# A change to a kernel

A Trainium2 kernel in raw Bass. Each change is traced through the code before it is run; then its result is given, and at the end why.

## The inputs

From the reference program:

~~~python
D_MODEL = 1024
BATCH = 1
SEQ = 1024
DEPTH = 1
D_FF = 2816
GLA_HEADS = 4
GLA_DK = D_MODEL // 2
GLA_DV = D_MODEL
GLA_HK = GLA_DK // GLA_HEADS
GLA_HV = GLA_DV // GLA_HEADS
GLA_GATE_RANK = 16
GLA_GATE_NORMALIZER = 16.0
GLA_CHUNK = 64
CONV_DIM = D_MODEL
CONV_WIDTH = 31
SPLIT_SIZES = (GLA_DK, GLA_DK, GLA_DV, GLA_GATE_RANK, GLA_DV, 2 * CONV_DIM, 2 * D_MODEL)
SPLIT_POINTS = tuple(int(s) for s in np.cumsum(SPLIT_SIZES)[:-1])
MIX_IN_WIDTH = int(sum(SPLIT_SIZES))
EPS = 1e-6
kernel_name = "hybrid_gla_conformer_conv_macaron"
_drawn_inputs = setup_inputs
def setup_inputs(seed: int = 0) -> dict:
    key = jax.random.key(seed)
    ks = jax.random.split(key, 24)
    f32 = jnp.float32
    L = DEPTH
    def nrm(k, shape, scale):
        return jax.random.normal(k, shape, f32) * scale
    def gain(k, shape):
        return 1.0 + 0.05 * jax.random.normal(k, shape, f32)
    return {
        "x": jax.random.normal(ks[0], (BATCH, SEQ, D_MODEL), f32),
        "ffn1_pre_g": gain(ks[1], (L, D_MODEL)),
        "ffn1_w_in": nrm(ks[2], (L, D_MODEL, 2 * D_FF), D_MODEL ** -0.5),
        "ffn1_w_out": nrm(ks[3], (L, D_FF, D_MODEL), D_FF ** -0.5),
        "ffn1_post_g": gain(ks[4], (L, D_MODEL)),
        "mix_pre_g": gain(ks[5], (L, D_MODEL)),
        "w_mix_in": nrm(ks[6], (L, D_MODEL, MIX_IN_WIDTH), D_MODEL ** -0.5),
        "gla_w_gate_up": nrm(ks[7], (L, GLA_GATE_RANK, GLA_DK), GLA_GATE_RANK ** -0.5),
        "gla_b_gate": nrm(ks[8], (L, GLA_DK), 0.1),
        "gla_norm_g": gain(ks[9], (L, GLA_HV)),
        "gla_w_proj": nrm(ks[10], (L, GLA_DV, D_MODEL), GLA_DV ** -0.5),
        "conv_dw_w": nrm(ks[11], (L, CONV_WIDTH, CONV_DIM), CONV_WIDTH ** -0.5),
        "conv_dw_b": nrm(ks[12], (L, CONV_DIM), 0.02),
        "conv_ln_g": gain(ks[13], (L, CONV_DIM)),
        "conv_ln_b": nrm(ks[14], (L, CONV_DIM), 0.02),
        "conv_w_proj": nrm(ks[15], (L, CONV_DIM, D_MODEL), CONV_DIM ** -0.5),
        "w_mix_out": nrm(ks[16], (L, D_MODEL, D_MODEL), D_MODEL ** -0.5),
        "mix_post_g": gain(ks[17], (L, D_MODEL)),
        "ffn2_pre_g": gain(ks[18], (L, D_MODEL)),
        "ffn2_w_in": nrm(ks[19], (L, D_MODEL, 2 * D_FF), D_MODEL ** -0.5),
        "ffn2_w_out": nrm(ks[20], (L, D_FF, D_MODEL), D_FF ** -0.5),
        "ffn2_post_g": gain(ks[21], (L, D_MODEL)),
    }
def setup_inputs(seed=0):
    import zlib
    import numpy as np
    out = dict(_drawn_inputs(seed))
    spreads = {}
    factors = {'conv_dw_b': 2.878, 'conv_ln_b': 5.617, 'ffn2_post_g': 3.473}
    for name, (base, spread) in spreads.items():
        noise = np.random.default_rng([zlib.crc32(name.encode()), seed]).standard_normal(out[name].shape)
        drawn = base * np.exp(spread * noise) if base else spread * noise
        out[name] = __import__('jax').numpy.asarray(drawn.astype(out[name].dtype))
    for name, factor in factors.items():
        out[name] = (out[name] * factor).astype(out[name].dtype)
    return out
~~~

## The kernel

This version passes the check below. Parts that the changes do not touch are left out, as marked.

~~~python
import concourse.bass as bass
from concourse import mybir
from contextlib import ExitStack
D, SEQ, DFF = 1024, 1024, 2816
HEADS, DK, DV, RANK = 4, 128, 256, 16
TAPS = 31
EPS = 1e-6
P = 128
KT = D // P
TT = SEQ // P
HALF = SEQ // 2
FB = DFF // P
# ... lines 13 to 23 left out
NP = len(PAIRS)
MIX_FORM = {"P1": "A11", "P2": "A12", "P6": "S2", "P5": "S1", "P7": "S3", "P4": "A22", "P3": "S4"}
# ... lines 26 to 30 left out
S_GP = S_G7 + 1
S_CP = S_GP + 4
# ... lines 33 to 37 left out
U_CP = U_GP + 8
U_END = U_CP + 8
# ... lines 40 to 42 left out
G_LN = G_HEAD + 16 * HEADS
G_CP = G_LN + 4
# ... lines 45 to 63 left out
def tile_done(s):
    if s < S_PAIR:
        return s + 1
    if s < S_B:
        return S_PAIR + form_at(s - S_PAIR, "P3") + 1
    return S_PAIR + 7 * NP + s - S_B + 1
# ... lines 70 to 73 left out
def place(s):
    return s % 2 if s < S_PAIR else (s + 1) % 2
# ... lines 76 to 78 left out
def made(j, name):
    at = form_at(j, name)
    first = 5 + 7 * (NP - 2)
    if first <= at < first + 7:
        at = first + LAST.index(name)
# ... lines 84 to 114 left out
def conv_at(c, w, half=0):
# ... lines 116 to 118 left out
PRODUCTS = {"P1": ("A11", "B11", "X"), "P2": ("A12", "B21", "X"), "P3": ("S4", "B22", "W"), "P4": ("A22", "T4", "X"),
# ... lines 120 to 139 left out
NM = FB // 2
OUT_ORDER = ("P1", "P6", "P5", "P7", "P4", "P3", "P2")
# ... lines 142 to 146 left out
TAIL = {"P2": 4}
DRAINED = {"P1": 0, "P6": 4, "P5": 8, "P7": 12, "P4": 20, "P3": 24, "P2": 28}
# ... lines 149 to 174 left out
def summed(n, l):
    name, m = out_step(l)
    return N_TSUM * n + NM * SUMMED.index(name) + m + 1
def whole_steps(l):
    return sum(1 for x in range(l) if x % NM < NM - TAIL.get(OUT_ORDER[x // NM], 1))
CPLACE = [0, 1, 2, 5, 6, 7, 3, 4]
# ... lines 181 to 187 stand in the diff
    return tiles.index((q, t)) + 1
XT_FILLS = ("B11", "B21", "B12", "B22", "T2", "T1", "T3", "T4")
XT_SUMS = ("T1", "T2", "T3", "T4")
XT_PIECE = {"B12": 0, "T3": 0, "B21": 1, "T4": 1, "B11": 2, "T1": 2, "B22": 3, "T2": 3}
FRONT_W2 = ("S2", "S1", "A11", "A12", "S3", "S4", "A22")
# ... lines 193 to 197 left out
def build(nc, x, ffn1_w_in, ffn1_w_out, ffn1_post_g, w_mix_in, gla_w_gate_up, gla_w_proj, conv_w_proj,
          w_mix_out, mix_post_g, ffn2_pre_g, ffn2_w_in, ffn2_w_out, ffn2_post_g, xt_c_in, cols_c, taps_c,
          ident_c, masks_c, out):
    F32, FR, U8 = mybir.dt.float32, mybir.dt.float32r, mybir.dt.uint8
# ... lines 202 to 208 left out
    o1v, o2v, omv = ktiles(ffn1_w_out), ktiles(ffn2_w_out), ktiles(w_mix_out)
# ... lines 210 to 221 left out
    with ctx:
        BASE = -(-nc.sbuf_base // 32) * 32
        def at(name, kb, shape, dt=F32):
            return nc.alloc_sbuf_tensor_at(name, shape, dt, offset=BASE + int(kb * 1024))
        XH = at("XH", 0, [P, KT, SEQ], FR)
        XL = at("XL", 32, [P, KT, SEQ], FR)
        w_raw = at("w_raw", 64, [P, 2, KT, 256])
# ... lines 229 to 235 stand in the diff
        sq_x = at("sq_x", 160, [P, 4, HALF])
        s_x = at("s_x", 176, [P, 2, HALF])
        XN0 = at("XN0", 64, [P, 4, HALF])
# ... lines 239 to 254 stand in the diff
        pw = at("pw", 48, [P, 2, 2, KT, P])
        ws = at("ws", 80, [P, 7, 2, 4, P], FR)
# ... lines 257 to 265 left out
        B12 = at("B12_out", 64, [P, NM, HALF])
# ... lines 267 to 299 left out
        gt = at("gt", 184, [P, 2, 2, 512])
        mt = at("mt", 192.25, [P, 2, 2, 512])
# ... lines 302 to 312 left out
        PU = nc.alloc_psum_tensor("PU", [P, 2, 2, 512], F32)
        PG = nc.alloc_psum_tensor("PG", [P, 2, 1024], F32)
        GL, CACC = PG[:, 0, :], PG[:, 1, :]
        BANK = {"X": [PU[:, p, 0, :] for p in range(2)], "Y": [PU[:, p, 1, :] for p in range(2)],
# ... lines 317 to 327 stand in the diff
            return {"A11": pw[:, par, 0, 0:4, :], "A12": pw[:, par, 0, 4:8, :],
                    "S3": pw[:, par, 1, 0:4, :], "A21": pw[:, par, 1, 0:4, :], "A22": pw[:, par, 1, 4:8, :]}[name]
        def mix_source(j, name):
            raw = w_raw[:, (S_PAIR + j) % 2, :, :]
            if name in ("S1", "S2", "S4"):
# ... lines 333 to 338 stand in the diff
        def mixed(j):
            return tmx[(j + 1) % 2]
        def norm_place(form):
            places = {"B11": XN0[:, :, :], "B12": XN[:, 0, :, :], "B22": XN[:, 1, :, :]}
            return places[form] if form in places else XT[:, XT_PIECE[form], :, :]
        def gate_place(e, half):
            return sq[:, half, :].rearrange("p (a t) -> p a t", a=2) if e == 1 else gt[:, half, :, :]
        def sem(name):
            return ctx.enter_context(nc.semaphore(name))
# ... lines 348 to 359 stand in the diff
        p1_taken, taken, gated0, gated1 = sem("p1_taken"), sem("taken"), sem("gated0"), sem("gated1")
# ... lines 361 to 369 left out
        xt_in = [[sem(f"xt_in{half}{i}") for i in range(len(c))] for half, c in enumerate(XT_PARTS)]
# ... lines 371 to 392 left out
        ot_lo, ct_lo, c_early, c_late, c_sum = [sem(n) for n in ("ot_lo", "ct_lo", "c_early", "c_late", "c_sum")]
# ... lines 394 to 399 stand in the diff
        y_done, y_drained = sem("y_done"), sem("y_drained")
        out_stored = sem("out_stored")
        block = ctx.enter_context(nc.Block())
        @block.sync
        def _(sp):
            def raw(s, par, parts):
                if s < 2:
                    sp.wait_ge(t_sum, 3 * NM)
                else:
                    sp.wait_ge(w_lo, raw_free(s - 2))
# ... lines 410 to 416 left out
                             (w_raw[:, par, 4:8, 0:P], va[:, 4:8, ds(ca, P)])])
# ... lines 418 to 427 stand in the diff
            def store_x(q, dst, done, t):
                sp.wait_ge(x_new, 8 * q + t + 1)
                sp.dma_start(dst[:, t, :], FACC[:, t * D:(t + 1) * D]).then_inc(done[t], 16)
# ... lines 431 to 675 left out
            for i in range(4):
                for half in range(2):
# ... lines 678 to 680 left out
                    else:
                        sp.wait_ge(mm_t, n - 1)
                    gates(n, 1)
                    sp.dma_start(mt[:, half, :, :],
                                 m_d[2 * i:2 * i + 2, :, half * HALF:(half + 1) * HALF].rearrange("a p t -> p a t"))\
                        .then_inc(mt_full[half], 16)
# ... lines 687 to 709 stand in the diff
            up_raw(1, w2v, 1)
# ... lines 711 to 720 left out
        def _(pe):
            def dense(dst, hi, lo, xh, xl, ks=range(KT), ready=None, halfway=None):
                for n, k in enumerate(ks):
                    if halfway and n == KT // 2:
                        halfway()
                    if ready and n in ready:
                        pe.wait_ge(*ready[n])
# ... lines 728 to 731 left out
            def unit(u, p, s, half, nblk, ready=None, ks=range(KT), halfway=None, between=None):
# ... lines 733 to 739 left out
                for b in range(nblk):
                    if b and between:
                        between()
                    col = slice(b * P, (b + 1) * P)
# ... lines 744 to 746 left out
            def rank_unit(u, half, ready):
# ... lines 748 to 756 left out
                col = slice(P, 2 * P)
# ... lines 758 to 773 left out
            def mix_product(j, name):
# ... lines 775 to 783 left out
                if name in ("P1", "P2") and j < 2:
                    pe.wait_ge(unit_free[p], U_B // 2)
# ... lines 786 to 793 left out
                else:
                    pe.wait_ge(m_copy, 3 * j + ("P6", "P7", "P4").index(name) + 1)
                dst = PU[:, p, 0 if name in ("P1", "P6", "P7", "P4") else 1, :]
                first, final = name in ("P1", "P2", "P5"), name in ("P2", "P3", "P4")
                for k in range(4):
                    pe.matmul(dst, form[:, 0, k, :], hi[:, k, :], start=first and k == 0, stop=False, skip_group_check=True)
                    pe.matmul(dst, form[:, 0, k, :], lo[:, k, :], start=False, stop=False, skip_group_check=True)
                    last = pe.matmul(dst, form[:, 1, k, :], hi[:, k, :], start=False, stop=final and k == 3,
                                     skip_group_check=True)
# ... lines 803 to 840 stand in the diff
                for fp in fps:
                    if n // 2 + fp // 2:
# ... lines 843 to 855 left out
            def product(n, name, j, par, slot=None, fills=None):
                form, xform, bank = PRODUCTS[name]
# ... lines 858 to 899 left out
            def x_transposes(n, form):
                tile0 = {"B11": 0, "B21": 0, "B12": 4, "B22": 4, "T1": 0, "T2": 4, "T3": 4, "T4": 0}[form]
                f0 = {"B11": 0, "B21": 4, "B12": 0, "B22": 4, "T1": 0, "T2": 4, "T3": 0, "T4": 4}[form]
# ... lines 903 to 909 stand in the diff
                    r = fills_of(n, form) + k
# ... lines 911 to 1006 left out
            def out_phase(n):
                def block(dst, s, t, first, final):
                    tok = slice(t * P, (t + 1) * P)
                    pe.matmul(dst, f_h[s][:, 0, tok], f_h[s][:, 1, :], start=first, stop=False)
                    pe.matmul(dst, f_h[s][:, 0, tok], f_l[s][:, 1, :], start=False, stop=False)
                    return pe.matmul(dst, f_l[s][:, 0, tok], f_h[s][:, 1, :], start=False, stop=final)
                def bank_free(q, t):
                    if q == 0:
                        pe.wait_ge(taken, T_BASE[n + 1] - (7, 7, 3, 0)[t])
                    elif q == 1:
                        pe.wait_ge(taken, T_BASE[n + 1])
                    else:
                        before = OUT_ORDER[q - 2]
                        pe.wait_ge(o_drained, N_DRAIN * n + DRAINED[before] + (2 * t + 2 if before == "P7" else t + 1))
                for l in range(N_L):
                    name, m = out_step(l)
                    q, s = l // NM, l % SETS
                    banks = (XB, YB)[q % 2]
                    tail = TAIL.get(name, 1)
# ... lines 1026 to 1168 left out
            def gp_part(half, b, ks, order=None):
                tok = slice(half * HALF, (half + 1) * HALF)
                col = slice(b * P, (b + 1) * P)
# ... lines 1172 to 1221 left out
            for i in range(4):
                for half in range(2):
                    ready = {n: (ct_lo, 8 * half + n + 1) for n in range(KT)} if i == 0 else None
# ... lines 1225 to 1228 left out
        @block.scalar
        def _(act):
            A = act.activation
            def hi(s, used, nblk=2):
                act.wait_ge(raw_full[s % 2], 32 * (s // 2 + 1))
# ... lines 1234 to 1253 stand in the diff
            def square(t, kind, junk):
# ... lines 1255 to 1268 left out
            def square_early(n, q, t):
                act.wait_ge(o_drained, N_DRAIN * n + DRAINED["P3"] + t - 3)
                half_square(t, 1, q, 2, 24 + t % 4)
            def square1(t, q, *ready):
                act.wait_ge(*ready)
                if t >= 4:
                    act.wait_ge(rs1, 8 * q + t - 3)
                square(t, 0, junk[q])
# ... lines 1277 to 1492 left out
            def s2(t):
                square2(t, 8, junk[0])
# ... lines 1495 to 1742 left out
            for k in range(KT):
                if k < KT - 1:
                    act.wait_ge(scaled, k + 1)
# ... lines 1746 to 1750 left out
            for half in range(2):
                act.wait_ge(unit_done, U_CP - 1 + half)
                for k in CT_KS:
                    act.wait_ge(c_act, k + 1)
                    A(XH[:, k, half * HALF:(half + 1) * HALF], CB[:, CPLACE[k], half * HALF:(half + 1) * HALF],
                      ACT.Copy).then_inc(xt_hi, 1)
                store_m(3, half)
            for i in range(4):
# ... lines 1759 to 1785 stand in the diff
            for t in range(4, TT):
                s1_late(1, 2, t)
        @block.vector
        def _(dve):
            TT_, STT, TS = dve.tensor_tensor, dve.scalar_tensor_tensor, dve.tensor_scalar
            posts = [0]
            def post(t, q):
                q0 = 8 * q
                f = FACC[:, t * D:(t + 1) * D]
                dve.wait_ge(rs1, q0 + t + 1)
                dve.wait_ge(x_full[t % 3], 16 * ((3, 3, 2)[t % 3] * (q0 // 8) + t // 3 + 1))
                res = xt_c[q][:, :] if t % 3 == 2 else xt[:, t % 3, :]
                r = st[:, 4 + t % 4:5 + t % 4]
                if t in POOL_TILES:
                    dve.wait_ge(pre_mul, multiplied(q, t))
                    STT(f, f, r, res, ALU.mult, ALU.add).then_inc(x_new, 1)
                    return
                dve.wait_ge(gb_full, 2 * q0 + 16)
                posts[0] += 1
                STT(f, f, r, gB[q][:, :], ALU.mult, ALU.mult).then_inc(post_a, 1)
                dve.wait_ge(post_a, posts[0])
                TT_(f, f, res, ALU.add).then_inc(x_new, 1)
# ... lines 1808 to 1816 left out
            def post_halves(t, q):
# ... lines 1818 to 1822 left out
                STT(f, f, st[:, 4 + t % 4:5 + t % 4], res, ALU.mult, ALU.add).then_inc(x_new, 1)
            def fill(banks, free, gain, half, hi0, fps=range(4)):
                for fp in fps:
                    for fi in range(2):
                        f = 2 * fp + fi
                        dve.wait_ge(xt_hi, hi0 + 8 * half + f + 1)
                        last = STT(XL[:, f, half * HALF:(half + 1) * HALF], banks(fp % 2, fi),
                                   cols[:, gain + f:gain + f + 1], XH[:, f, half * HALF:(half + 1) * HALF],
                                   ALU.mult, ALU.subtract)
                    last.then_inc(free[fp % 2], 1)
            def u_fill(gain, half, hi0, fps=range(4)):
# ... lines 1834 to 1844 stand in the diff
                dve.wait_ge(gain_in, 16)
                dve.wait_ge(x_stored[t], 32)
                STT(f, f, st[:, 20 + t % 4:21 + t % 4], gP[:, :], ALU.mult, ALU.mult).then_inc(xn_ready, 1)
            def quarter(t, part):
                return FACC[:, t * D + part * HALF:t * D + (part + 1) * HALF]
# ... lines 1850 to 1858 left out
            def x_rest(n, form, ks=range(4)):
                for k in ks:
                    dve.wait_ge(x_hi, N_X * n + 4 * FILLS.index(form) + k + 1)
                    hi, lo = XF[form]
                    TT_(lo[:, k, :], TB[form][k], hi[:, k, :], ALU.subtract).then_inc(x_lo, 1)
            def sums(n, j, par, pairs):
                a11, a12, a21, a22 = (form_source(f, par) for f in ("A11", "A12", "S3", "A22"))
                s1, s2, s4 = (form_source(f, par) for f in ("S1", "S2", "S4"))
# ... lines 1867 to 1881 left out
            def take(n, j, par, name):
                front = isinstance(j, int) and j < 2
                c11, c21 = (u3, sb1) if front else (sb1, u3)
# ... lines 1885 to 1913 left out
            index = {}
# ... lines 1915 to 2009 left out
            def drain(n, name, t):
                q, base = OUT_ORDER.index(name), N_DRAIN * n
                bank = (XB, YB)[q % 2][t]
                c11, c12, c22, c21 = out_tile(t, 0, 1), out_tile(t, 1, 1), out_tile(t, 1, 0), out_tile(t, 0, 0)
# ... lines 2014 to 2065 left out
            def xsq_add(half, k):
# ... lines 2067 to 2069 left out
                first = sq_x[:, (KT * half) % 4, :] if k == 1 else s_x[:, half, :]
# ... lines 2071 to 2099 left out
            def xt_sum(form):
                t1, t2, t3, t4 = (XT[:, XT_PIECE[f], :, :] for f in ("T1", "T2", "T3", "T4"))
# ... lines 2102 to 2236 left out
            t0, t1 = tf
# ... lines 2238 to 2539 left out
            TS(st[:, 0:TT], PG[:, 0, 0:TT], EPS, None, ALU.add).then_inc(g_free[0], 1)
# ... lines 2541 to 2547 left out
            for k in range(KT):
                TT_(c_tile(k), c_tile(k), PG[:, 1, :], ALU.mult).then_inc(scaled if k < KT - 1 else g_free[1], 1)
            gated(3, 0)
            for half in range(2):
                for n, k in enumerate(CT_KS):
                    tok = slice(half * HALF, (half + 1) * HALF)
                    dve.wait_ge(xt_hi, 32 + 8 * half + n + 1)
# ... lines 2555 to 2561 stand in the diff
                    dve.wait_ge(gt_full[half], 48 + 16 * (i + 1))
# ... lines 2563 to 2585 stand in the diff
            drain(1, "P2", 0), gain_half(4, 2, 0)
            for t in range(1, 4):
                drain(1, "P2", t), post_halves(3 + t, 2), gain_half(4 + t, 2, 0)
            post_halves(7, 2)
        @block.gpsimd
        def _(pool):
            PT, PS = pool.tensor_tensor, pool.tensor_scalar
            def lo(s, nblk=2):
                pool.wait_ge(w_hi, tile_done(s))
                c = slice(0, nblk * P)
                PT(w_l[:, place(s), :, c], w_raw[:, s % 2, :, c], w_h[:, place(s), :, c], ALU.subtract).then_inc(w_lo, 1)
            def form_rest(n, name, j, par, slot=None):
                pool.wait_ge(form_hi, forms_done(n, j, name))
                i = SLOTS.index(slot or name)
                PT(ws[:, i, 1, :, :], form_source(name, par), ws[:, i, 0, :, :], ALU.subtract).then_inc(form_lo, 1)
# ... lines 2601 to 2623 left out
            def form_sums(j, par):
                a11, a12, a21, a22 = (form_source(f, par) for f in ("A11", "A12", "S3", "A22"))
                s1, s2, s4 = (form_source(f, par) for f in ("S1", "S2", "S4"))
# ... lines 2627 to 2644 left out
            def hidden_phase(n):
# ... lines 2646 to 2651 left out
                    form_rest(n, name, 3, 1)
                with pool.Fori(2, FB // 2) as i:
# ... lines 2654 to 2663 stand in the diff
                pool.wait_ge(pow_in, pows)
                PT(dst, src, half_c[:, 0:n], ALU.pow).then_inc(done, 1)
            def rs(kind, t, q0, pows):
                j = t % 4
                if kind == 1:
                    if t >= 4:
                        pool.wait_ge(x_new, q0 + t - 3)
                    pool.wait_ge(sq1, q0 + t + 1)
                    m = 1.0 if q0 == 8 else 4.0
                    rstd(st[:, j:j + 1], st[:, 4 + j:5 + j], 1, m / D, pows, rs1, m * EPS)
                    if t in POOL_TILES:
                        f = FACC[:, t * D:(t + 1) * D]
                        pool.wait_ge(gb_full, 2 * q0 + 16)
                        PT(f, f, gB[q0 // 8][:, :], ALU.mult).then_inc(pre_mul, 1)
                else:
                    if q0 != 8 and t >= 4:
                        pool.wait_ge(xn_ready, q0 - 8 + t - 3)
                    pool.wait_ge(sq2, q0 - 8 + t + 1)
                    rstd(st[:, 12 + j:13 + j], st[:, 20 + j:21 + j], 1, 1.0 / D, pows, rs2)
            def rs_early(t, q):
                j = 24 + t % 4
                pool.wait_ge(sq_half, 4 * (q // 2) + t - 3)
                PS(st[:, j:j + 1], st[:, j:j + 1], 1.0, 4.0 * EPS, ALU.mult, ALU.add).then_inc(half_eps, 1)
            def rs_late(t, q, pows):
# ... lines 2688 to 2690 left out
                pool.wait_ge(sq1, 8 * q + t + 1)
                pool.nop(nofuse=True)
# ... lines 2693 to 2706 stand in the diff
            pool.wait_ge(const_set, 3)
            hidden_phase(0)
            for t in range(4):
                rs(1, t, 0, t + 1)
            rs(2, 0, 8, 5)
            pool.wait_ge(w_hi, tile_done(0))
# ... lines 2713 to 2718 left out
            PT(w_l[:, par, :, P:2 * P], w_raw[:, par, :, P:2 * P], w_h[:, par, :, P:2 * P], ALU.subtract).then_inc(w_lo, 1)
# ... lines 2720 to 2736 left out
            def mix_sum(j, name):
# ... lines 2738 to 2742 left out
                a11, a12, a21, a22 = (mix_source(j, f) for f in ("A11", "A12", "A21", "A22"))
                s1, s2, s4 = (mix_source(j, f) for f in ("S1", "S2", "S4"))
# ... lines 2745 to 2838 left out
            for n, k in enumerate(range(OT_EARLY, KT)):
                for half in range(2):
                    tok = slice(half * HALF, (half + 1) * HALF)
                    pool.wait_ge(xt_hi, 16 + 2 * OT_EARLY + 2 * n + half + 1)
                    PT(XL[:, k, tok], og[:, k % 2, tok], XH[:, k, tok], ALU.subtract).then_inc(ot_lo, 1)
            vrf = vr[:, :, :].rearrange("p a n -> p (a n)")
            pool.wait_ge(c_early, 16 * (KT - 2))
            for k in range(1, KT - 2):
                if k > 1:
                    pool.wait_ge(c_sum, k - 1)
                PT(vrf, CB[:, CPLACE[0], :] if k == 1 else vrf, CB[:, CPLACE[k], :], ALU.add).then_inc(c_sum, 1)
# ... lines 2850 to 2852 left out
            PT(st[:, 8:8 + TT], st[:, 0:TT], half_c[:, :], ALU.pow).then_inc(rs_ready, 1)
            lo(S_CP)
# ... lines 2855 to 2867 stand in the diff
            for t in range(4):
                rs(1, t, 16, 40 + t + 1)
# ... lines 2870 to 2899 left out
~~~

## The check

Each version is built for the chip and then run in the instruction-level simulator with its race detector on. The run must end, and the outputs must be finite and agree with the reference within bounds. A version can fail by a data race, a semaphore race, a deadlock, NaN or inf, wrong values, a read of memory that it has not written, or a refusal by the build. The simulator fills memory that was never written with NaN and refuses most reads of bytes that still belong to an earlier tile.

## Change 1, to the kernel above

~~~diff
--- before.py
+++ after.py
@@ -181,7 +181,15 @@
 GP_KS = list(range(KT))
 OT_EARLY = KT - 2
 CT_KS = [7, 3, 0, 1, 2, 4, 5, 6]
-OUT_KS = [0, 5, 1, 2, 3, 4, 6, 7]
+N_M = 4 * len(OUT_ORDER)
+M_TAIL = {"P2": 2}
+M_STEP_0, W_SUM_0 = KT - 1, KT - 1
+def m_set(l):
+    return (4, 5, 2, 3)[l] if l < 4 else l % 4
+def m_drained(name, t):
+    return DRAINED[name] + (2 * t + 2 if name == "P7" else t + 1)
+def s_made(name, m):
+    return {"S1": 2 * m + 1, "S2": 2 * m + 2, "S3": 9 + m, "S4": 13 + m}[name]
 POOL_TILES = (1, 3, 5)
 def multiplied(q, t):
     tiles = [(a, b) for a in range(3) for b in POOL_TILES if b < 4 or a == 1]
@@ -229,7 +237,12 @@
         w_h = at("w_h", 80, [P, 2, KT, 256], FR)
         w_l = at("w_l", 96, [P, 2, KT, 256], FR)
         FACC = at("FACC", 112, [P, TT * D])
-        HW = [at(f"HW{half}", kb, [P, KT, 2, HALF], FR) for half, kb in enumerate((112, 144))]
+        HR = at("HR", 144, [P, 2, KT, HALF])
+        HS = at("HS", 0, [P, 4, 4, HALF])
+        WQ = {f: at(f"W{f}", kb, [P, 4, HALF]) for f, kb in {"B11": 112, "B12": 120, "B22": 176, "B21": 208}.items()}
+        WT = at("WT", 80, [P, 3, 4, HALF])
+        m_h = [at(f"m_h{s}", kb, [P, 2, HALF], FR) for s, kb in enumerate((192.25, 200.25, 64, 72, 128, 136))]
+        m_l = [at(f"m_l{s}", kb, [P, 2, HALF], FR) for s, kb in enumerate((196.25, 108, 68, 76, 132, 140))]
         XT = at("XT", 112, [P, 4, 4, HALF])
         XN = at("XN", 32, [P, 2, 4, HALF])
         E = at("E_front", 100, [P, 2, HALF])
@@ -239,16 +252,12 @@
         W0 = at("W0", 72, [P, 2, KT, P])
         diag_x = at("diag_x", 180, [P, 2, HALF])
         x_row = at("x_row", 168, [P, 2, HALF])
-        o_raw = at("o_raw", 176, [P, 2, D])
-        o_h = [at(f"o_h{k}", kb, [P, D], FR) for k, kb in enumerate((72, 0, 8, 16, 24, 64, 192.25, 200.25))]
-        o_l = [at(f"o_l{k}", kb, [P, D], FR) for k, kb in enumerate((76, 4, 12, 20, 28, 68, 196.25, 108))]
         xt = at("xt", 184, [P, 2, D])
         gB = [at(f"gB{n}", kb, [P, D]) for n, kb in enumerate((192, 32, 192))]
         junk_xl = at("junk_xl", 32, [P, KT, 2, HALF])
         junk = [junk_xl[:, 0:2, 1, :]] + [at(f"junk{n}", kb, [P, 2, HALF])[:, :, :] for n, kb in ((1, 36), (2, 196))]
         xt_c = [at(f"xt_c{n}", kb, [P, D]) for n, kb in enumerate((200.25, 40, 200.25))]
         gP = at("gP", 44, [P, D])
-        hf = at("hf", 200.25, [P, 2, 512])
         XF = {f: (at(f"{f}h", kb, [P, 4, HALF], FR), at(f"{f}l", kb + 8, [P, 4, HALF], FR))
               for f, kb in {"B21": 0, "B22": 16, "T3": 32, "T1": 64, "B11": 144, "T2": 160, "T4": 176}.items()}
         XF["B12"] = (at("B12h", 176, [P, 4, HALF], FR), at("B12l", 184, [P, 4, HALF], FR))
@@ -317,11 +326,8 @@
                 "Z": [PG[:, p, 0:512] for p in range(2)], "W": [PG[:, p, 512:1024] for p in range(2)]}
         TB = {f: [BANK["Z"][0], BANK["W"][0], BANK["X"][0], BANK["Y"][0]] if f in ("T3", "T4") else
               [BANK["Z"][0], BANK["W"][0], BANK["W"][1], BANK["Y"][1]] for f in FILLS}
-        OUTB = [[PG[:, 0, 0:512], PG[:, 0, 512:1024]], [PG[:, 1, 0:512], PG[:, 1, 512:1024]],
-                [PU[:, 0, 0, :], PU[:, 0, 1, :]], [PU[:, 1, 0, :], PU[:, 1, 1, :]]]
         XB = [PU[:, 0, 0, :], PU[:, 0, 1, :], PU[:, 1, 1, :], PU[:, 1, 0, :]]
         YB = [PG[:, 0, 0:512], PG[:, 0, 512:1024], PG[:, 1, 0:512], PG[:, 1, 512:1024]]
-        MIXB = [OUTB[0], OUTB[1], OUTB[3], OUTB[2]]
         def form_source(name, par):
             if name in ("S1", "S2", "S4"):
                 return s_sum[:, ("S1", "S2", "S4").index(name), :, :]
@@ -333,6 +339,20 @@
                 return ms[:, ("S1", "S2", "S4").index(name), :, :]
             f, k = {"A11": (0, 0), "A12": (0, 4), "A21": (P, 0), "S3": (P, 0), "A22": (P, 4)}[name]
             return raw[:, k:k + 4, f:f + P]
+        def m_hidden(l):
+            m = l % 4
+            name = OUT_ORDER[l // 4]
+            if name in ("P1", "P2"):
+                return HR[:, 1, m + (4 if name == "P2" else 0), :]
+            if name == "P4":
+                return HR[:, 0, 4 + m, :]
+            return HS[:, int(MIX_FORM[name][1]) - 1, m, :]
+        def m_weights(l):
+            m = l % 4
+            name = OUT_ORDER[l // 4]
+            if name in ("P1", "P2", "P3"):
+                return WQ[PRODUCTS[name][1]][:, m, :]
+            return WT[:, {"P5": 0, "P6": 1, "P7": 2, "P4": 0}[name], m, :]
         def quadrant(x, name):
             k, half = 4 * (int(name[1]) - 1), int(name[2]) - 1
             return x[:, k:k + 4, half * HALF:(half + 1) * HALF]
@@ -348,12 +368,12 @@
         raw_full = [sem("raw_full0"), sem("raw_full1")]
         w_hi, w_lo = sem("w_hi"), sem("w_lo")
         o_full = [sem("o_full0"), sem("o_full1")]
-        o_hi, o_lo = sem("o_hi"), sem("o_lo")
+        m_hi, mw_lo = sem("m_hi"), sem("mw_lo")
         unit_done = sem("unit_done")
         unit_free = [sem("unit_free0"), sem("unit_free1")]
         g_done = sem("g_done")
         g_free = [sem("g_free0"), sem("g_free1")]
-        h_hi, h_lo = sem("h_hi"), sem("h_lo")
+        hs_sum, mh_lo = sem("hs_sum"), sem("mh_lo")
         gate_full = [sem("gate_full0"), sem("gate_full1")]
         up_full = [sem("up_full0"), sem("up_full1")]
         form_sum, form_hi, form_lo, p_done = sem("form_sum"), sem("form_hi"), sem("form_lo"), sem("p_done")
@@ -394,6 +414,9 @@
         m_ready, centred, sq_ready, sq_sum, rs_ready, diag_ready, scaled, c_act, mm_t = [sem(n) for n in (
             "m_ready", "centred", "sq_ready", "sq_sum", "rs_ready", "diag_ready", "scaled", "c_act", "mm_t")]
         second_full = [sem("second_full0"), sem("second_full1")]
+        m_step, wt_sum = scaled, c_sum
+        quarter_full = {"B11": (o_full[0], 16), "B12": (o_full[1], 16), "B22": (second_full[0], 32),
+                        "B21": (second_full[1], 32)}
         gt_full = [sem("gt_full0"), sem("gt_full1")]
         mt_full = [sem("mt_full0"), sem("mt_full1")]
         m_stored = [sem("m_stored0"), sem("m_stored1")]
@@ -418,10 +441,9 @@
             def wide(s, par, va, ca):
                 raw(s, par, [(w_raw[:, par, 0:4, :], va[:, 0:4, ds(ca, 2 * P)]),
                              (w_raw[:, par, 4:8, :], va[:, 4:8, ds(ca, 2 * P)])])
-            def oraw(n):
-                if n >= 2:
-                    sp.wait_ge(o_lo, n - 1)
-                sp.dma_start(o_raw[:, n % 2, :], omv[:, OUT_KS[n], :]).then_inc(o_full[n % 2], 16)
+            def out_quarter(form):
+                k, c = 4 * (int(form[1]) - 1), HALF * (int(form[2]) - 1)
+                sp.dma_start(WQ[form][:, :, :], omv[:, k:k + 4, c:c + HALF]).then_inc(quarter_full[form][0], 16)
             def residual(q, src, t):
                 buf = xt_c[q][:, :] if t % 3 == 2 else xt[:, t % 3, :]
                 sp.dma_start(buf, src[:, t, :]).then_inc(x_full[t % 3], 16)
@@ -687,23 +709,18 @@
                 s = S_CP + i + 1
                 if i == 0:
                     sp.wait_ge(sq_sum, KT - 1)
-                    oraw(0)
-                    oraw(1)
+                    out_quarter("B11")
                 elif i < 3:
                     wide(s, s % 2, wcv, (i + 1) * 2 * P)
-            oraw(2)
+                    out_quarter("B12" if i == 1 else "B22")
+            out_quarter("B21")
             sp.wait_ge(mm_t, 7)
             residual(1, x1_d, 0)
             sp.wait_ge(mm_t, 8)
-            oraw(3)
             post_gain(1, mix_post_g)
-            oraw(4)
             residual(1, x1_d, 1)
-            oraw(5)
             residual(1, x1_d, 2)
-            oraw(6)
             pre_gain(ffn2_pre_g)
-            oraw(7)
             gate_raw(0, w2v, 0)
             up_raw(0, w2v, 0)
             gate_raw(1, w2v, 1)
@@ -803,38 +820,42 @@
                 last.then_inc(m_done, 1)
             def g_wait(p, n):
                 pe.wait_ge(g_free[p], n)
-            def mix_block(half, t, c, ks):
-                dst = MIXB[t][c]
-                tok = slice(t * P, (t + 1) * P)
-                col = slice(c * 512, (c + 1) * 512)
-                for k in ks:
-                    x = HW[half]
-                    pe.matmul(dst, x[:, k, 0, tok], o_h[k][:, col], start=(k == 0), stop=False)
-                    pe.matmul(dst, x[:, k, 0, tok], o_l[k][:, col], start=False, stop=False)
-                    last = pe.matmul(dst, x[:, k, 1, tok], o_h[k][:, col], start=False, stop=(k == KT - 1))
-                return last
             def mix_out():
-                for p in range(2):
-                    g_wait(p, G_CP // 2)
-                for n, k in enumerate(OUT_KS):
-                    pe.wait_ge(h_lo, 2 * (k // 2) + 1)
-                    pe.wait_ge(o_lo, n + 1)
-                    if k == KT - 1:
-                        break
-                    if k < KT - 2:
-                        for t in (0, 1, 3, 2) if k == 0 else range(4):
-                            if k == 0 and t >= 2:
-                                pe.wait_ge(unit_free[3 - t], U_END // 2)
-                            for c in range(2):
-                                mix_block(0, t, c, (k,))
-                for t in range(4):
-                    for c in range(2):
-                        mix_block(0, t, c, (KT - 2, KT - 1)).then_inc(y_done, 1)
-                pe.wait_ge(h_lo, KT)
-                for t in range(4):
-                    for c in range(2):
-                        pe.wait_ge(y_drained, 2 * t + c + 1)
-                        mix_block(1, t, c, range(KT)).then_inc(y_done, 1)
+                def block(dst, s, t, first, final):
+                    tok = slice(t * P, (t + 1) * P)
+                    pe.matmul(dst, m_h[s][:, 0, tok], m_h[s][:, 1, :], start=first, stop=False)
+                    pe.matmul(dst, m_h[s][:, 0, tok], m_l[s][:, 1, :], start=False, stop=False)
+                    return pe.matmul(dst, m_l[s][:, 0, tok], m_h[s][:, 1, :], start=False, stop=final)
+                def bank_free(q, t):
+                    if q == 0:
+                        g_wait(t // 2, G_CP // 2)
+                    elif q == 1:
+                        pe.wait_ge(unit_free[t // 2], U_END // 2)
+                    else:
+                        pe.wait_ge(y_drained, m_drained(OUT_ORDER[q - 2], t))
+                def ready(l):
+                    pe.wait_ge(mh_lo, l + 1)
+                    pe.wait_ge(mw_lo, l + 1)
+                for l in range(N_M):
+                    q, m = l // 4, l % 4
+                    banks, tail = (YB, XB)[q % 2], M_TAIL.get(OUT_ORDER[q], 1)
+                    if 4 - tail <= m < 3:
+                        continue
+                    if m < 3:
+                        ready(l)
+                    for t in range(4):
+                        if m == 0:
+                            bank_free(q, t)
+                        if m < 3:
+                            last = block(banks[t], m_set(l), t, m == 0, False)
+                            continue
+                        for x in range(l - tail + 1, l + 1):
+                            if t == 0:
+                                ready(x)
+                            last = block(banks[t], m_set(x), t, False, x == l)
+                        last.then_inc(y_done, 1)
+                    if m < 3:
+                        last.then_inc(m_step, 1)
             def transposes(banks, free, done, n, p0, half, fps):
                 if fps[0] == 0:
                     pe.wait_ge(xn_ready, p0 - 8 + 4 * half + 4)
@@ -903,7 +924,7 @@
                 ready = {"B11": (xn_ready, 12), "B12": (xn_ready, 16), "T1": (t12_sum, 4),
                          "T2": (t12_sum, 8), "T3": (t34_sum, 4), "T4": (t34_sum, 8)}
                 if form in ("B11", "B21"):
-                    pe.wait_ge(y_drained, 14 if form == "B11" else 16)
+                    pe.wait_ge(y_drained, m_drained("P2", 1 if form == "B11" else 3))
                 if form in ready:
                     pe.wait_ge(*ready[form])
                 for k in range(4):
@@ -1234,20 +1255,28 @@
                 if used is not None:
                     act.wait_ge(unit_done, used)
                 A(w_h[:, place(s), :, 0:nblk * P], w_raw[:, s % 2, :, 0:nblk * P], ACT.Copy).then_inc(w_hi, 1)
-            def ohi(n):
-                k = OUT_KS[n]
-                act.wait_ge(o_full[n % 2], 16 * (n // 2 + 1))
-                if k == 0:
-                    act.wait_ge(w_lo, tile_done(S_CP + 2))
-                elif k == 5:
+            def out_hi(l):
+                name, m, s = OUT_ORDER[l // 4], l % 4, m_set(l)
+                if name == "P1":
+                    act.wait_ge(mm_t, 4)
+                elif name in ("P4", "P2"):
+                    act.wait_ge(mm_t, 8)
+                else:
+                    act.wait_ge(hs_sum, s_made(MIX_FORM[name], m))
+                if name in ("P1", "P2", "P3"):
+                    act.wait_ge(*quarter_full[PRODUCTS[name][1]])
+                else:
+                    act.wait_ge(wt_sum, W_SUM_0 + {"P6": 2, "P5": 1, "P7": 3, "P4": 4}[name])
+                if l in (2, 3):
                     act.wait_ge(w_lo, tile_done(S_CP + 3))
-                elif k == 6:
+                elif l in (4, 5):
                     act.wait_ge(mm_t, 8)
-                elif k == 7:
-                    act.wait_ge(h_lo, 8)
-                else:
-                    act.wait_ge(unit_done, U_END)
-                A(o_h[k][:, :], o_raw[:, n % 2, :], ACT.Copy).then_inc(o_hi, 1)
+                elif l > 5 and m == 3:
+                    act.wait_ge(y_done, 4 * (l // 4 - 1) + 4)
+                elif l > 5:
+                    act.wait_ge(m_step, M_STEP_0 + 3 * (l // 4 - 1) + m + 1)
+                A(m_h[s][:, 0, :], m_hidden(l), ACT.Copy)
+                A(m_h[s][:, 1, :], m_weights(l), ACT.Copy).then_inc(m_hi, 1)
             def facc(t):
                 return FACC[:, t * D:(t + 1) * D]
             squares = [0, 0, 0]
@@ -1759,27 +1788,19 @@
                 s = S_CP + i + 1
                 if i < 3:
                     hi(s, U_CP + 2 * i)
-                if i == 0:
-                    act.wait_ge(ct_lo, 2 * KT)
-                elif i == 3:
-                    ohi(0)
-                    ohi(1)
-                for half in range(2):
-                    act.wait_ge(mm_t, 2 * i + half + 1)
-                    A(HW[half][:, 2 * i:2 * i + 2, 0, :], hf[:, :, :], ACT.Copy).then_inc(h_hi, 1)
-            for n in range(2, KT):
-                ohi(n)
+            for l in range(24):
+                out_hi(l)
             def s1(t):
-                square1(t, 1, y_drained, 2 * t + 2)
+                square1(t, 1, y_drained, m_drained("P2" if t > 3 else "P4", t % 4))
             def s2(t):
                 square2(t, 16, junk[1])
-            s1(0), s1(1), s2(0), s1(2), s2(1), s1(3), s2(2), s2(3)
+            s1(0), s1(1), out_hi(24), s1(2), out_hi(25), s1(3), s2(0), out_hi(26), s2(1), out_hi(27), s2(2), s2(3)
             front_forms(1, 0, 6)
-            s1(4), s2(4), s1(5), s2(5), s1(6)
+            s1(4), s1(5)
             x_fill(1, "B11")
-            s1(7)
+            s2(4), s1(6)
             x_fill(1, "B21")
-            s2(6), s2(7)
+            s2(5), s1(7), s2(6), s2(7)
             front_rest(1)
             hidden_phase(1)
             out_phase(1, 2)
@@ -1834,11 +1855,50 @@
                 fill(lambda p, b: PU[:, p, b, :], unit_free, gain, half, hi0, fps)
             def g_fill(gain, half, hi0):
                 fill(lambda p, b: PG[:, p, b * 512:(b + 1) * 512], g_free, gain, half, hi0)
-            def mix_drain(half, t):
-                for c in range(2):
-                    dve.wait_ge(y_done, 8 * half + 2 * t + c + 1)
-                    f = (4 * half + t) * D + c * 512
-                    dve.tensor_copy(FACC[:, f:f + 512], MIXB[t][c]).then_inc(y_drained, 1)
+            def out_lo(l):
+                s = m_set(l)
+                dve.wait_ge(m_hi, l + 1)
+                TT_(m_l[s][:, 0, :], m_hidden(l), m_h[s][:, 0, :], ALU.subtract).then_inc(mh_lo, 1)
+            def weight_sum(n):
+                b11, b12, b21, b22 = (WQ[f][:, :, :] for f in ("B11", "B12", "B21", "B22"))
+                t1, t2, t3 = (WT[:, x, :, :] for x in range(3))
+                dst, x, y = ((t1, b12, b11), (t2, b22, t1), (t3, b22, b12), (t1, b21, t2))[n]
+                for form in (("B11", "B12"), ("B22",), (), ("B21",))[n]:
+                    dve.wait_ge(*quarter_full[form])
+                if n == 0:
+                    dve.wait_ge(unit_done, U_END)
+                elif n == 1:
+                    dve.wait_ge(wt_sum, W_SUM_0 + 1)
+                elif n == 3:
+                    dve.wait_ge(mw_lo, 12)
+                    dve.wait_ge(wt_sum, W_SUM_0 + 2)
+                TT_(dst, x, y, ALU.subtract).then_inc(wt_sum, 1)
+            def mix_drain(name, t):
+                q = OUT_ORDER.index(name)
+                bank = (YB, XB)[q % 2][t]
+                place = lambda c, half: FACC[:, (4 * half + t) * D + c * 512:(4 * half + t) * D + c * 512 + 512]
+                c11, c12, c22, c21 = place(0, 1), place(1, 1), place(1, 0), place(0, 0)
+                dve.wait_ge(y_done, 4 * q + t + 1)
+                if name == "P1":
+                    op = dve.tensor_copy(c11, bank)
+                elif name == "P6":
+                    dve.wait_ge(y_drained, m_drained("P1", t))
+                    op = TT_(c21, bank, c11, ALU.add)
+                elif name == "P5":
+                    dve.wait_ge(y_drained, m_drained("P6", t))
+                    op = TT_(c12, bank, c21, ALU.add)
+                elif name == "P7":
+                    dve.wait_ge(y_drained, m_drained("P5", t))
+                    TT_(c22, bank, c12, ALU.add).then_inc(y_drained, 1)
+                    op = TT_(c21, bank, c21, ALU.add)
+                elif name == "P4":
+                    dve.wait_ge(y_drained, m_drained("P7", t))
+                    op = TT_(c21, bank, c21, ALU.add)
+                elif name == "P3":
+                    op = TT_(c12, bank, c12, ALU.add)
+                else:
+                    op = TT_(c11, bank, c11, ALU.add)
+                op.then_inc(y_drained, 1)
             def pre(t):
                 f = FACC[:, t * D:(t + 1) * D]
                 dve.wait_ge(rs2, 8 + t + 1)
@@ -2555,7 +2615,11 @@
                     TT_(XL[:, k, tok], CB[:, CPLACE[k], tok], XH[:, k, tok], ALU.subtract).then_inc(ct_lo, 1)
                 if half == 0:
                     gated(3, 1)
+            dve.wait_ge(ct_lo, 2 * KT)
             for i in range(4):
+                if i == 3:
+                    for l in range(4):
+                        out_lo(l)
                 for half in range(2):
                     n = 2 * i + half
                     dve.wait_ge(unit_done, U_CP + n + 1)
@@ -2563,23 +2627,29 @@
                     TT_(gt[:, half, :, :], PU[:, half, :, :], gt[:, half, :, :], ALU.mult).then_inc(unit_free[half], 1)
                     dve.wait_ge(unit_free[half], U_CP // 2 + i + 1)
                     dve.wait_ge(mt_full[half], 16 * (i + 1))
-                    TT_(hf[:, :, :], gt[:, half, :, :], mt[:, half, :, :], ALU.add).then_inc(mm_t, 1)
-                    dve.wait_ge(h_hi, n + 1)
-                    k = slice(2 * i, 2 * i + 2)
-                    TT_(HW[half][:, k, 1, :], hf[:, :, :], HW[half][:, k, 0, :], ALU.subtract).then_inc(h_lo, 1)
+                    TT_(HR[:, half, 2 * i:2 * i + 2, :], gt[:, half, :, :], mt[:, half, :, :], ALU.add).then_inc(mm_t, 1)
+            weight_sum(0)
+            weight_sum(1)
+            for l in range(4, 24):
+                out_lo(l)
+                if l == 4:
+                    weight_sum(2)
+                elif l == 13:
+                    weight_sum(3)
+                if l in (6, 10, 14, 18, 22):
+                    for t in range(4):
+                        mix_drain(OUT_ORDER[(l - 6) // 4], t)
+            post(0, 1), out_lo(24), out_lo(25), post(1, 1), pre(0), out_lo(26), post(2, 1), pre(1)
             for t in range(4):
-                mix_drain(0, t)
-            post(0, 1), post(1, 1), pre(0), post(2, 1), pre(1), post(3, 1), pre(2), pre(3)
-            mix_drain(1, 0), post(4, 1)
-            mix_drain(1, 1), pre(4), post(5, 1)
-            mix_drain(1, 2), pre(5)
-            mix_drain(1, 3)
+                mix_drain("P3", t)
+            out_lo(27), post(3, 1), pre(2), pre(3)
+            for t in range(4):
+                mix_drain("P2", t)
+            post(4, 1)
             x_rest(1, "B11")
-            post(6, 1)
+            post(5, 1), pre(4)
             x_rest(1, "B21")
-            pre(6)
-            post(7, 1)
-            pre(7)
+            post(6, 1), pre(5), post(7, 1), pre(6), pre(7)
             front_rest(1)
             hidden_phase(1)
             out_phase(1, 2)
@@ -2654,10 +2724,22 @@
                     for a in range(2):
                         for name in SLOTS:
                             form_rest(n, name, 2 * i + a, a)
-            def olo(n):
-                k = OUT_KS[n]
-                pool.wait_ge(o_hi, n + 1)
-                PT(o_l[k][:, :], o_raw[:, n % 2, :], o_h[k][:, :], ALU.subtract).then_inc(o_lo, 1)
+            def out_lo(l):
+                s = m_set(l)
+                pool.wait_ge(m_hi, l + 1)
+                PT(m_l[s][:, 1, :], m_weights(l), m_h[s][:, 1, :], ALU.subtract).then_inc(mw_lo, 1)
+            def hidden_sum(name, m):
+                a11, a12, a21, a22 = HR[:, 1, m, :], HR[:, 1, 4 + m, :], HR[:, 0, m, :], HR[:, 0, 4 + m, :]
+                s1, s2, s3, s4 = (HS[:, x, m, :] for x in range(4))
+                dst, x, y, op = {"S1": (s1, a21, a22, ALU.add), "S2": (s2, s1, a11, ALU.subtract),
+                                 "S3": (s3, a11, a21, ALU.subtract), "S4": (s4, a12, s2, ALU.subtract)}[name]
+                if name == "S1":
+                    pool.wait_ge(mm_t, 8)
+                elif name == "S2":
+                    pool.wait_ge(hs_sum, s_made("S1", m))
+                elif name == "S4":
+                    pool.wait_ge(hs_sum, s_made("S2", m))
+                PT(dst, x, y, op).then_inc(hs_sum, 1)
             def rstd(src, dst, n, scale, pows, done, eps=EPS):
                 pool.nop(nofuse=True)
                 PS(src, src, scale, eps, ALU.mult, ALU.add).then_inc(pow_in, 1)
@@ -2693,14 +2775,6 @@
                 PT(st[:, j:j + 1], st[:, j:j + 1], st[:, 24 + j:25 + j], ALU.add).then_inc(pow_in, 1)
                 pool.wait_ge(pow_in, pows)
                 PT(st[:, 4 + j:5 + j], st[:, j:j + 1], half_c[:, 0:1], ALU.pow).then_inc(rs1, 1)
-            def staggered(q0, p0, ts, pows):
-                for t in (*ts, None):
-                    if t is not None:
-                        pows += 1
-                        rs(1, t, q0, pows)
-                    if t is None or t > ts[0]:
-                        pows += 1
-                        rs(2, ts[-1] if t is None else t - 1, p0, pows)
             pool.memset(half_c[:, :], -0.5).then_inc(const_set, 1)
             pool.memset(one_c[:, :], 1.0).then_inc(const_set, 1)
             pool.memset(ones_m[:, :], 1.0 / D).then_inc(const_set, 1)
@@ -2855,13 +2929,21 @@
             for i in range(4):
                 if i < 3:
                     lo(S_CP + i + 1)
-            for k in range(KT):
-                olo(k)
-            staggered(8, 16, range(4), 24)
+            for l in range(4):
+                out_lo(l)
+            for m in range(4):
+                hidden_sum("S1", m), hidden_sum("S2", m), out_lo(4 + m)
+            for m in range(4):
+                hidden_sum("S3", m), out_lo(8 + m)
+            for m in range(4):
+                out_lo(12 + m), hidden_sum("S4", m)
+            for l in range(16, 24):
+                out_lo(l)
+            rs(1, 0, 8, 25), rs(1, 1, 8, 26), out_lo(24), rs(1, 2, 8, 27), out_lo(25), rs(1, 3, 8, 28), rs(2, 0, 16, 29)
+            out_lo(26), rs(2, 1, 16, 30), out_lo(27), rs(2, 2, 16, 31), rs(2, 3, 16, 32)
             front_forms(1, 0, 6)
-            rs(1, 4, 8, 33), rs(2, 4, 16, 34)
-            rs(1, 5, 8, 35), rs(2, 5, 16, 36)
-            rs(1, 6, 8, 37), rs(1, 7, 8, 38)
+            rs(1, 4, 8, 33), rs(1, 5, 8, 34), rs(2, 4, 16, 35)
+            rs(1, 6, 8, 36), rs(2, 5, 16, 37), rs(1, 7, 8, 38)
             rs(2, 6, 16, 39), rs(2, 7, 16, 40)
             front_rest(1)
             hidden_phase(1)
~~~

### Trace

1. The diff, in order.
- Constants: `M_TAIL`, `M_STEP_0`, `W_SUM_0`, `m_set`, `m_drained`, `s_made` are new; `OUT_KS` goes.
- Buffers (KB): `HW`, `o_raw`, `o_h`, `o_l`, `hf` go. New are `HR` 144-176, `HS` 0-32, `WQ` at 112, 120, 176 and 208 (8 each), `WT` 80-104, and six `m_h`/`m_l` sets.
- Banks: `OUTB` and `MIXB` go; the mix output uses `XB` and `YB`.
- Helpers: `m_hidden`, `m_weights`.
- Semaphores: `m_hi`, `mw_lo`, `hs_sum`, `mh_lo` are new; `m_step` is `scaled`, `wt_sum` is `c_sum`, and `quarter_full` uses `o_full` and `second_full`.
- SP: `out_quarter` replaces `oraw`.
- PE: `mix_out` becomes seven products; the `y_drained` gates in `x_transposes` change.
- ACT: `out_hi`, and a new order of `s1`/`s2`.
- DVE: `out_lo`, `weight_sum`, `mix_drain`, and a new order of `post`/`pre`.
- Pool: `out_lo`, `hidden_sum`, and a new order of `rs`.

2. Algebra. `hidden_sum` gives S1=A21+A22, S2=S1-A11, S3=A11-A21, S4=A12-S2. `weight_sum` gives T1=B12-B11, T2=B22-T1, T3=B22-B12, and `(t1, b21, t2)` gives minus T4. The drains make c21=P1+P6, c12=c21+P5, c22=c12+P7, c21+=P7, c21+=P4 (sign already turned), c12+=P3, c11+=P2. `MIX_FORM` sends P6, P5, P7, P3 to `HS` 1, 0, 2, 3, as `hidden_sum` writes them. Values agree with the seven-product scheme.

3. Counters. `y_drained` steps by 4, 4, 4, 8, 4, 4, 4, total 32, matching `DRAINED`. `y_done` steps by 4 per product. `m_step` gains three per product from base 7; `scaled` was incremented for k=0..6, seven times. For `c_sum` five increments are printed; the lines that would supply two more are left out, and the author's 7 fits eight tiles being summed.

4. Set reuse. l=0..3 use sets 4,5,2,3; l=4,5 take sets 0,1; l=6 takes set 2 and waits `m_step` 7+0+3=10, when P1 m=2 has been multiplied. l=7 waits `y_done` 4. l=8 waits 7+3+1=11, P6 m=0. Last: l=27 waits `y_done` 24, P3's end. PE itself waits `mh_lo` and `mw_lo`, so the DVE and Pool readers of `m_h` are covered. Closed.

5. Memory under the sets. Do sets 2,3 (64-80) hit `w_raw`? l=2,3 wait `w_lo` for tile `S_CP+3`, the last. Sets 0,1 (192.25-204.25 and 108-112) lie over `mt`, `vr` and `w_l`; l=4,5 wait `mm_t` 8, after every conv unit. Sets 4,5 (128-144) lie in tiles 4..7 of `FACC`; P1's drain writes there only after `y_done`, when PE has read them.

6. `WQ` under `FACC`. P6's drain writes tiles 0..3 (112-128), over B11 and B12. B11's ACT and Pool readers precede P1's matmuls. DVE's last read of B12 is `weight_sum(2)` at l=4, before the P6 drain at l=10 on the same queue, and that drain's `y_done` follows PE's wait for `mh_lo` 8, which `out_lo(7)` gives after that read. Whether B11's load at 112, gated by `sq_sum`, meets an earlier tenant depends on left-out allocations, as does the room at 208-216. Neither is decidable here.

7. `WT`. `weight_sum(0)` waits `unit_done` `U_END`, so `w_h` and `w_l` are no longer read. `weight_sum(3)` overwrites T1; it waits `mw_lo` 12, so l=8..11 (P5) have been split by both ACT and Pool. `hidden_sum("S1", m)` waits `mm_t` 8 before writing `HS` over `XH`. Closed.

8. Deadlock. DVE drains P1 after `out_lo(6)`, whose `out_hi(6)` needs of P1 only the first three steps. P5's banks need P1 drained (l=6), P7's need P6 drained (l=10), and P4's need P5 drained (l=14). `weight_sum(3)` at l=13 needs Pool only through l=11. Tail: DVE runs post 0, lo 24, lo 25, post 1, pre 0, lo 26, post 2, pre 1, P3 drains, lo 27. ACT runs s1(0), s1(1), hi 24, s1(2), hi 25, s1(3), s2(0), hi 26, s2(1), hi 27. Pool's order fits both, and `pows` runs 25..40 without a gap. No cycle in the printed lines.

9. Banks within the mix phase. q=0 uses `YB` after `g_wait(t // 2, ...)`, q=1 uses `XB` after `unit_free[t // 2]`; `YB[0..1]` are `PG[:, 0]`, `YB[2..3]` are `PG[:, 1]`. P2 is q=6, so it lies in `YB`. Later products wait for the drain of the product two before, tile by tile. Closed.

10. Banks handed to the next transposes. The gate is now `pe.wait_ge(y_drained, m_drained("P2", 1 if form == "B11" else 3))`: 28+2=30 for B11 and 32 for B21. Which banks does B11 use? `TB` gives every form except T3/T4 `[BANK["Z"][0], BANK["W"][0], BANK["W"][1], BANK["Y"][1]]`, and `x_rest` reads `TB[form][k]` for k=0..3. `BANK["W"][1]` is `PG[:, 1, 512:1024]`, which is `YB[3]`. So k=2 of B11 overwrites the bank of P2's t=3 block.

11. Does value 30 cover it? 30 is reached after the drains of t=0 and t=1, that is `YB[0]` and `YB[1]` (Z0, W0). `YB[3]` is drained at 32. The old gate, 14, meant eight plus t=0,1,2 of the second half; with `MIXB = [OUTB[0], OUTB[1], OUTB[3], OUTB[2]]` that covered `PG[:,0]`, `PG[:,1]` and `PU[:,1]`, which holds all four banks of B11. The new figure lost `PG[:,1]`.

12. Can another wait order it? The `xn_ready` 12 gate comes from `pre(3)`, which DVE issues before the P2 drains, so it says nothing of them. `x_rest("B11")` and `post(4, 1)` come after the drains; `x_rest("B11")` is B11's consumer, and no printed wait of B11 is on `post(4, 1)`. A reuse wait for `W1` inside the left-out body would refer to earlier fills of that bank; none of those follows P2. Y1 is `XB[2]`, last used by P3 and drained earlier on DVE. So only k=2 is exposed.

13. Timing. At 30, DVE still has t=2 and t=3 to copy out, by the Trainium skill's VectorE page about 120+512 cycles each, some 0.66 µs. PE needs only two groups of four 128-column transposes before k=2. The write can land while DVE is reading, or about to read, `YB[3]`. The Trainium skill's PSUM page says two engines on one bank and quadrant at once collide, with no hardware arbitration; a detector flags the missing order whatever the timing.

14. Weighing. Algebra, counters, set reuse and queue order close on the printed lines. The unordered pair is PE's B11 k=2 transposes into `PG[:, 1, 512:1024]` against DVE's `mix_drain("P2", 3)`. It follows directly from 30 against 32. Left-out allocation lines carry a smaller risk. The forecast is a data race on a PSUM bank.

Verdict before the run: it fails with a data race (chance of passing: 12 in 100).

### Result

The version failed with a data race.

~~~text
PsumBankConflict: PSUM bank conflict (core 0): PE WRITE(PG) and the earlier DVE READ(PG) both use PSUM bank 7, partitions 0-31, and nothing orders them: the earlier instruction is DVE instruction #1393 and engine PE is only synchronized with DVE instructions through #1391.
Prior Instruction I-15410 : DVE TensorTensor wait:S[y_done]>=28 out=[dt.float32@FACC_54_set+7168:[[8192, 128], [1, 512]]] in=[dt.float32@PG_set+1536:[[2048, 128], [1, 512]], dt.float32@FACC_54_set+7168:[[8192, 128], [1, 512]]] op=AluOpType.add  update:S[y_drained]++1
Current Instruction I-8249 :  PE Matmult out=[dt.float32@PG_set+1536:[[2048, 128], [1, 128]]] in=[dt.float32@ident_189_set:[[128, 128], [1, 128]], dt.float32@FACC_54_set+256:[[8192, 128], [1, 128]]] start_tensor_calc=True stop_tensor_calc=True is_transpose=True tile_size=(128, 128) tile_position=(0, 0) 
~~~

## Trying a fix

Steps 10 and 11 found this: the PE transpose writes PG offset 1536, `YB[3]`, bank 7, while DVE #1393 (`y_done` 28) drains P2's t=3. PE is synchronized only through #1391, `y_drained` 30. B11 must wait for 32, before its k=2.

~~~diff
--- before.py
+++ after.py
@@ -925,5 +925,5 @@
                          "T2": (t12_sum, 8), "T3": (t34_sum, 4), "T4": (t34_sum, 8)}
                 if form in ("B11", "B21"):
-                    pe.wait_ge(y_drained, m_drained("P2", 1 if form == "B11" else 3))
+                    pe.wait_ge(y_drained, m_drained("P2", 3))
                 if form in ready:
                     pe.wait_ge(*ready[form])
~~~

At 32 every P2 drain is complete, so all four B11 banks are free; P3's drains of `XB` come earlier on DVE. No deadlock arises: those drains need only `y_done` 28, issued by PE before these transposes, and `x_rest` comes after them. No count or buffer changes. The remaining risk is a second fault hidden behind the first, in memory reused after the mix or in left-out lines of the next phase. Chance of passing: 80 in 100.

The patched version passed the check.

The run confirms the order; the patched version was not run on a chip. The patch cures the fault but orders more than needed: k=0 and k=1, in Z0 and W0, now wait for tiles 2 and 3 as well, so the change's early start is given up. "those drains need only `y_done` 28" is false: they also queue behind `out_lo(27), post(3, 1), pre(2), pre(3)`, whose printed waits need no B11 transpose.

## Why change 1 failed

A shared drain counter frees a bank only at the count of that bank's own tile. Where the start gate is the only wait, as for B11 here, it must therefore cover the latest-drained of the four banks, as the old gate of 14 did with `MIXB`. A second wait for 32 before k=2 would also order the write.

The Trainium skill's PSUM page says a TensorE write and a VectorE read on one bank and quadrant together raise `PSUM_COLLISION` with wrong data, and nothing arbitrates.

The trace in hindsight. The cause is the one the trace reached, in steps 10 and 11, and the message confirms it. Step 11's recount of the old gate also holds.

One count is false: step 3 says that `m_step` gains three per product, but P2 gives two, since its `M_TAIL` of 2 skips m=2; no printed wait counts those. Step 3's base of 7 for `c_sum` and step 6's tenants of 112 and 208 rested on left-out lines, and step 12's dismissal of a hidden bank wait was an inference that the message bears out. The patched version leaves the counters, sets and buffers alone and passes, so the simulator found no fault there.

To carry over. When a product's tiles change PSUM banks, map each bank the next phase writes to the tile drained last from it, and recount the shared drain semaphore to that tile, unless another wait already orders the write.
